# A change to a kernel

A Trainium2 kernel in raw Bass. Each change is traced through the code before it is run; then its result is given, and at the end why.

## The inputs

From the reference program:

~~~python
D_MODEL = 1024
BATCH = 1
SEQ = 256
DEPTH = 1
CHUNK = 64
Q_BLOCK = 128
EPS = 1e-6
MLA_HEADS = 8
QK_NOPE = 64
QK_ROPE = 32
QK_HEAD = QK_NOPE + QK_ROPE
V_HEAD = 64
Q_LORA = 256
KV_LORA = 128
ROPE_THETA = 10000.0
LRU_WIDTH = 1024
LRU_BLOCKS = 8
LRU_BW = LRU_WIDTH // LRU_BLOCKS
CONV_WIDTH = 4
LRU_C = 8.0
PEER_HEADS = 8
N_KEYS = 128
N_EXPERTS = N_KEYS * N_KEYS
PEER_DKEY = 256
PEER_HALF = PEER_DKEY // 2
PEER_TOPK = 16
TOKEN_BLOCK = 128
IN_COLS = Q_LORA + KV_LORA + QK_ROPE + 2 * LRU_WIDTH + 2 * D_MODEL
IN_SPLITS = [Q_LORA, Q_LORA + KV_LORA, Q_LORA + KV_LORA + QK_ROPE,
             Q_LORA + KV_LORA + QK_ROPE + LRU_WIDTH,
             Q_LORA + KV_LORA + QK_ROPE + 2 * LRU_WIDTH]
N_HEADS_ATTN = 8
HEAD_DIM = 64
ATTN_WIDTH = N_HEADS_ATTN * HEAD_DIM
MOBA_BLOCK = 256
MOBA_TOPK = 3
Q_CHUNK = 32
ROPE_THETA_2 = 500000.0
ROT_DIM = HEAD_DIM // 4
CONV_WIDTH_2 = 512
CONV_K = 3
N_BRANCH = 2
N_GROUPS = 4
EXPERTS_PER_GROUP = 8
TOPK_IN_GROUP = 2
N_MOD = 6
def setup_inputs(seed=0):
    out = dict(first_inputs(seed))
    for name, value in second_inputs(seed + 1).items():
        if name != "x":
            out[name + "_2"] = value
    return out
def setup_inputs(seed=0):
    import zlib
    import numpy as np
    out = dict(_drawn_inputs(seed))
    spreads = {}
    factors = {'norm1_g': 6.223,
     'q_a_norm_g': 8.0,
     'kv_a_norm_g': 8.0,
     'q_norm_g': 8.0,
     'k_norm_g': 8.0,
     'conv_b': 4.096,
     'b_rg': 8.0,
     'b_ig': 7.972,
     'norm2_g': 15.865,
     'g_norm1_2': 5.715,
     'g_norm2_2': 28.944,
     'g_q_2': 64.0,
     'g_k_2': 64.0,
     'conv_b_2': 64.0,
     'b_rg_2': 64.0,
     'b_re_2': 64.0}
    for name, (base, spread) in spreads.items():
        noise = np.random.default_rng([zlib.crc32(name.encode()), seed]).standard_normal(out[name].shape)
        drawn = base * np.exp(spread * noise) if base else spread * noise
        out[name] = __import__('jax').numpy.asarray(drawn.astype(out[name].dtype))
    for name, factor in factors.items():
        out[name] = (out[name] * factor).astype(out[name].dtype)
    return out
~~~

## The kernel

This version passes the check below. Parts that the changes do not touch are left out, as marked.

~~~python
import math
from contextlib import ExitStack
import numpy as np
import concourse.bass as bass
from concourse import mybir
from concourse.alu_op_type import AluOpType as ALU
F32 = mybir.dt.float32
I32 = mybir.dt.int32
U32 = mybir.dt.uint32
ACT = mybir.ActivationFunctionType
AX = mybir.AxisListType
P = 128
T = 256
TT = T // P
D = 1024
DC = D // P
# ... lines 17 to 23 left out
PH = 8
NKEY = 128
TOPK = 16
NEXP = 32
# ... lines 28 to 30 left out
OVER = 16
NSLOT = 6
SLAB = 4096
NROW = 8
NPAIR = TT * PH
# ... lines 36 to 88 left out
def constants():
# ... lines 90 to 92 left out
    parts.append(("ident", (p == j)))
    parts.append(("ones", np.ones((P, P))))
    parts.append(("before", (p < j)))
# ... lines 96 to 98 left out
    parts.append(("bound1", np.concatenate([chunked, full, chunked], 1)))
    parts.append(("bound2", np.concatenate([causal, full, causal], 1)))
    parts.append(("slot4", np.broadcast_to(np.arange(P) % SLOTS, (P, P))))
# ... lines 102 to 104 left out
    parts.append(("fold", fold))
    parts.append(("iota32", np.broadcast_to(np.arange(32), (P, 32))))
    freq1 = (1.0 / (np.float32(10000.0) ** (np.arange(0, ROT1, 2, dtype=np.float32) / np.float32(ROT1)))).astype(np.float32)
    parts.append(("freq", np.broadcast_to(freq1, (P, 16))))
    freq2 = (np.float32(500000.0) ** (-np.arange(0, ROT2, 2, dtype=np.float32) / np.float32(ROT2))).astype(np.float32)
    ang = (np.arange(T, dtype=np.float32)[:, None] * freq2[None, :]).astype(np.float32).reshape(TT, P, 8).transpose(1, 0, 2)
    parts.append(("cos2", np.cos(ang.astype(np.float64)).reshape(P, 16)))
    parts.append(("sin2", np.sin(ang.astype(np.float64)).reshape(P, 16)))
# ... lines 113 to 116 left out
    return where, np.ascontiguousarray(np.concatenate([np.asarray(a, np.float32) for _, a in parts], 1))
def attention_plan(tag, fill):
    out = [(f"{tag}qT{i}", "A" if i % 2 else "D", []) for i in range(8)]
    out.append((f"{tag}S0", "D", []))
    for h in range(HEADS):
        if h + 1 < HEADS:
            out.append((f"{tag}S{h + 1}", "D", []))
        if h < HEADS - 1:
            out += fill.get(h, [])
        if h == 4:
            out.append((f"{tag}O0", "D", []))
        out.append((f"{tag}PT{h}", "A", []))
        if h == 5:
            out.append((f"{tag}AT0", "A", []))
# ... lines 131 to 133 left out
def first_fill():
    fill = {h: [(f"mg{4 + h}", "A", [f"in_mg{2 + h // 2}"] if h % 2 else [])] for h in range(4)}
    for i, h in enumerate((4, 5, 6, 7)):
# ... lines 137 to 143 left out
def make_plan():
    pl = [("ss1", "D", []), ("cq", "D", []), ("ckr", "D", ["in_small"]), ("lx0", "D", []), ("sscq", "D", [])]
# ... lines 146 to 155 left out
    pl += [("pq0", "A", []), ("ht0", "A", []), ("ht1", "A", []), ("sc0", "A", []), ("ht2", "A", []), ("ht3", "A", [])]
    for h in range(1, PH):
        pl += [(f"pq{h}", "A", [f"w_query{h // 2}"] if h % 2 else []), (f"sc{h}", "A", ["keys"] if h == PH - 1 else [])]
# ... lines 159 to 170 left out
    pl += [("rt0", "D", []), ("rt1", "D", [])] + [(f"hu{i}", "A", []) for i in range(4)]
    pl += [("pos", "D", []), ("cnt", "D", [])]
    return pl
def bank_plan(plan):
    banks, turn = [], 0
    tail = {"rt0": 4, "rt1": 5, "hu0": 0, "hu1": 1, "hu2": 2, "hu3": 3, "pos": 7, "cnt": 6}
    for name, _, _ in plan:
        if name in tail:
            banks.append(tail[name])
        elif name[:2] in ("ht", "acc"[:2]) and name[-1] in "0123" and name[:-1] in ("ht", "acc"):
            banks.append(int(name[-1]))
        elif name[:2] in ("pq", "sc") and name[2:].isdigit():
            banks.append(4 + turn % 4)
            turn += 1
        else:
            banks.append(len(banks) % 8)
    before, last = [], {}
    for n, b in enumerate(banks):
        before.append(last.get(b))
        last[b] = n
# ... lines 191 to 195 left out
def program(nc, g, out, ctx):
# ... lines 197 to 199 left out
    NCST = max(b for _, b in CST.values())
    def sb(name, shape, dt=F32):
        return ctx.enter_context(nc.sbuf_tensor(name, shape, dt))
    def sem(name):
        return ctx.enter_context(nc.semaphore(name))
    slabs = sb("weight_slabs", [P, NSLOT, SLAB])
    rows = sb("gathered_rows", [P, 4, 2 * D])
    xT = sb("xT", [P, DC, T])
    hT = sb("hT", [P, DC, T])
    cols = sb("columns", [P, NCOL])
    rowv = sb("row_vectors", [P, NROWV])
    cst = sb("constants_sb", [P, NCST])
    mod = sb("modulation", [P, 2, 48])
    amul = sb("amul", [P, 4, DC])
    crow = sb("silu_c_rows", [P, D])
# ... lines 215 to 222 left out
    zero = sb("zero", [P, P])[:, :]
    posf = sb("positions_f32", [P, TT])
    work = sb("work", [P, 10324])
    def view(at, n, pat=None, **kw):
        a = work[:, at:at + n]
        return a.rearrange(pat, **kw) if pat else a
    rows_flat = rows[:, :, :].rearrange("p a b -> p (a b)")
    def slot_view(q):
        return slabs[:, q, :] if q < NSLOT else rows_flat[:, 4096 * (NSLOT + 1 - q):4096 * (NSLOT + 2 - q)]
    def C(name, n=None):
        a, b = COL[name]
        return cols[:, a:b] if n is None else cols[:, a + n:a + n + 1]
    def K(name):
        a, b = CST[name]
        return cst[:, a:b]
# ... lines 238 to 241 left out
    ps = [ctx.enter_context(nc.psum_tensor(f"bank{i}", [P, 512], F32)) for i in range(8)]
    PLAN = make_plan()
    INDEX = {name: n for n, (name, _, _) in enumerate(PLAN)}
    BANK, BEFORE = bank_plan(PLAN)
    def evacs(engine, last_index):
        return sum(1 for _, e, _ in PLAN[:last_index + 1] if e == engine)
    chunk_ready = sem("chunk_ready")
    emptied = {"A": sem("chunk_emptied_by_scalar"), "D": sem("chunk_emptied_by_vector")}
    def bank(name):
        return ps[BANK[INDEX[name]]]
    def wait_emptied(eng, name):
        n = INDEX[name]
        e = PLAN[n][1]
        eng.wait_ge(emptied[e], evacs(e, n))
    NORMS = {n: i + 1 for i, n in enumerate(("n1", "lora", "aqk", "n2", "n3", "bqk", "n4"))}
    def cols_of(w, a, b):
        return w[:, a:b].rearrange("(c p) n -> p c n", p=P)
    def slab3(c, n):
        return lambda s: s[:, 0:c * n].rearrange("p (c n) -> p c n", n=n)
    SL = slabs_layout()
    slot_of = {}
    for n, entry in enumerate(SL):
        slot_of[entry[0]] = n % NSLOT
# ... lines 265 to 267 left out
    late = late[late.index("in2_0"):]
    for n, name in enumerate(late):
        slot_of[name] = cycle[n % NSLOT]
    MOE_SLOT = [cycle[(len(late) + q) % NSLOT] for q in range(6)]
    SL += [("moe2_w1", SLAB)] + [(f"moe{e}_{w}", SLAB) for e in range(2) for w in ("w1", "w3", "w2")] + [("moe2_w3", SLAB)]
    A0 = QC + KVC + KRC
    for q in range(6):
        slot_of[f"moe{q // 3}_{('w1', 'w3', 'w2')[q % 3]}"] = MOE_SLOT[q]
    slot_of["moe2_w1"], slot_of["moe2_w3"] = NSLOT, NSLOT + 1
    SLAB_AT = {name: n for n, (name, _) in enumerate(SL)}
    SLOT = [slot_of[name] for name, _ in SL]
    slab_before, last_in = [], {}
    for n, (name, _) in enumerate(SL):
        slab_before.append(last_in.get(SLOT[n]))
        last_in[SLOT[n]] = name
    slab_done = {s: n for n, (_, _, done) in enumerate(PLAN) for s in done}
    loads_of_slot, slab_value = [0] * (NSLOT + 2), []
    for n in range(len(SL)):
# ... lines 286 to 297 stand in the diff
    act_step = sem("act_step")
    zero_ready = sem("zero_ready")
    silu_ready, square_ready = sem("silu_ready"), sem("square_ready")
    var_ready, std_ready = sem("var_ready"), sem("std_ready")
    scaled_ready, h_ready = sem("scaled_ready"), sem("h_ready")
    trig_arg, trig_done = sem("trig_arg"), sem("trig_done")
    lora_sq, lora_ready = sem("lora_squares"), sem("lora_ready")
    lam_exp = sem("lambda_exp")
    lru_const = sem("lru_constants")
    conv_ready = sem("conv_ready")
    gate_val = sem("gate_value")
    decay_ready, decay_sq = sem("decay_ready"), sem("one_minus_a2")
    input_scale = sem("input_scale")
    lru_root = sem("lru_root")
    rec_ready = sem("rec_ready")
    qk_in, qk_square, qk_ready = sem("qk_in"), sem("qk_square"), sem("qk_ready")
    bias_ready, exp_ready = sem("max_ready"), sem("exp_ready")
    y_ready, x_ready, x_part = sem("y_ready"), sem("x_ready"), sem("x_part_ready")
    stored = sem("stored")
# ... lines 317 to 319 left out
    row_in = [sem(f"row{k}_gathered") for k in range(NROW)]
    row_free = [sem(f"row{k}_free") for k in range(NROW)]
# ... lines 322 to 326 left out
    m_pwt, m_w2, m_comb = sem("moe_place_turned"), sem("moe_w2_done"), sem("moe_combined")
    pick_ready, x4_out, xt_out = sem("moe_pick_ready"), sem("moe_x4_out"), sem("moe_xt_out")
    hp_out, silu_out, hid_ready = sem("moe_hp_out"), sem("moe_silu_out"), sem("moe_hidden_ready")
    place_ready, placeT_out = sem("moe_place_ready"), sem("moe_placeT_out")
    y0_out, y1_out = sem("moe_y0_out"), sem("moe_y1_out")
# ... lines 332 to 337 left out
    cq = rows_flat[:, 6400:6912].rearrange("p (c t) -> p c t", c=2)
# ... lines 339 to 365 left out
    sc = view(0, 4096, "p (h n) -> p h n", h=PH)
# ... lines 367 to 370 left out
    hot = view(6400, 512, "p (s k j) -> p s k j", s=2, k=TOPK)
    carrier = view(9188, 1)
    stage = view(6912, 256)
    diag = view(7168, NROW * P, "p (k n) -> p k n", k=NROW)
# ... lines 375 to 382 left out
    eidx = view(8192, NPAIR * TOPK, "p (b n) -> p b n", b=NPAIR).bitcast(I32)
    gsoft = view(8448, NPAIR * TOPK, "p (b n) -> p b n", b=NPAIR)
    gsum = view(8704, 2 * NPAIR, "p (b n) -> p b n", b=NPAIR)
# ... lines 386 to 388 left out
    row_at = [rows[:, k, :] for k in range(4)]
    row_at += [slabs[:, 4 + k // 2, (k % 2) * 2 * D:(k % 2 + 1) * 2 * D] for k in range(4)]
# ... lines 391 to 404 left out
    oh = view(6736, 512, "p (o e) -> p o e", o=OVER)
    oh2 = view(7248, 512, "p (o e) -> p o e", o=OVER)
    oact = view(7760, 16)
    keyb = view(7776, 100, "p (t n) -> p t n", t=TT)
    wb = view(7876, 100, "p (t n) -> p t n", t=TT)
    etabf = view(7976, 52)
    etab = view(8028, 52).bitcast(I32)
    npair_sb = etab[:, 50:51]
    oshift = view(8080, 16)
    gexp4 = view(8096, 8, "p (t n) -> p t n", t=TT)
    cntv = view(8104, 32)
    pick = view(8192, 128, "p (b t s) -> p b t s", b=2, t=TT)
    x4s = view(2816, 512)
    xts = view(3328, 512, "p (b c a s) -> p b c a s", b=2, c=4, a=2)
    hps = view(8320, 512)
    sil = view(8832, 128, "p (c s) -> p c s", c=4)
    hts = view(8960, 128, "p (c s) -> p c s", c=4)
    place = view(2560, 256, "p (t n) -> p t n", t=TT)
# ... lines 423 to 428 stand in the diff
    def _(sp):
        sp.dma_start(crow[:, :], g["c_row"].partition_broadcast(P)).then_inc(c_in, 16)
        for n, (name, words) in enumerate(SL):
            if slab_before[n] in slab_done:
                sp.wait_ge(chunk_ready, slab_done[slab_before[n]] + 1)
            if slab_before[n] in DOTTED:
                sp.wait_ge(dots_done, DOTTED.index(slab_before[n]) + 1)
            if name == "ada1":
                sp.dma_start(xT[:, :, :], g["xT"]).then_inc(x_in, 16)
                sp.dma_start(cst[:, :], g["constants"]).then_inc(consts_in, 16)
                sp.dma_start(cols[:, :], g["columns"]).then_inc(consts_in, 16)
            if name == "in_lx0":
                sp.dma_start(posn[:, :], g["pos"]).then_inc(extras_in, 16)
                sp.dma_start(rowv[:, :], g["rows"].partition_broadcast(P)).then_inc(extras_in, 16)
                sp.dma_start(wroute[:, :, :], g["w_route"]).then_inc(extras_in, 16)
            if name == "bda0":
                sp.wait_ge(dots_done, DOTTED.index("ada11") + 1)
                sp.dma_start(crow[:, :], g["c_row_2"].partition_broadcast(P)).then_inc(c_in, 16)
            if name == "in2_0":
                for k in range(NROW):
                    sp.wait_ge(row_in[k], 16 * NPAIR * TOPK // NROW)
            if name in late[4:6]:
                sp.wait_ge(chunk_ready, INDEX["acc3"] + 1)
            if name == "moe2_w1":
                sp.wait_ge(chunk_ready, INDEX["bS7"] + 1)
            if name == "moe2_w3":
                sp.wait_ge(chunk_ready, INDEX["xp3"] + 1)
            if name.startswith("moe"):
                src = g[f"{name[5:]}_moe"][int(name[3])]
            else:
                src = g["slabs"][n, :, 0:words]
            sp.dma_start(slot_view(SLOT[n])[:, 0:words], src).then_inc(slab_loaded[SLOT[n]], 16)
# ... lines 461 to 483 stand in the diff
            for par in range(2):
                e = sp.value_load(etab[0:1, bass.ds(i * 2 + par, 1)], min_val=0, max_val=NEXP - 1)
                for w in range(3):
                    slot = BLOCK_SLOTS[4 + par][w]
                    sp.wait_ge(m_w2 if w == 2 else m_w13, (i * 2 + par - 1) * (2 if w == 2 else 1))
# ... lines 489 to 497 stand in the diff
            n = INDEX[name]
            if BEFORE[n] is not None:
                wait_emptied(pe, PLAN[BEFORE[n]][0])
            return ps[BANK[n]]
        def slab(name):
            n = SLAB_AT[name]
            pe.wait_ge(slab_loaded[SLOT[n]], slab_value[n])
# ... lines 505 to 510 stand in the diff
                for k in range(nk):
                    if fresh is not None and t == 0:
                        pe.wait_ge(h_ready, DC * fresh + k + 1)
                    last = nc.tensor.matmul(b[:, t * T:(t + 1) * T], w[:, k, f0 + t * P:f0 + (t + 1) * P],
                                            rhs(k) if callable(rhs) else rhs[:, k, :], start=(k == 0), stop=(k == nk - 1))
            done(last)
        def turn4(name, src, ready=None):
            b = begin(name)
            if ready:
                pe.wait_ge(*ready)
            for q in range(4):
                last = nc.tensor.transpose(b[:, q * P:(q + 1) * P], src(q), ident)
            done(last)
        def sum_squares(name, n):
            b = begin(name)
            for k in range(DC):
                if k % 2 == 0:
                    pe.wait_ge(square_ready, 4 * n + k // 2 + 1)
                last = nc.tensor.matmul(b[:, 0:T], ones, sqx[:, k, :], start=(k == 0), stop=(k == DC - 1))
            done(last)
        def attention(tag, hd, nth, fill):
            for i in range(8):
# ... lines 533 to 538 left out
                done(last)
            def scores(h):
# ... lines 541 to 543 left out
                done(nc.tensor.matmul(b[:, P:P + T], q[:, P:T], k, start=True, stop=True))
            wait_emptied(pe, f"{tag}qT6")
            wait_emptied(pe, f"{tag}qT7")
            def weighted(grp):
# ... lines 548 to 557 left out
                done(last)
# ... lines 559 to 562 left out
            for h in range(HEADS):
                if h + 1 < HEADS:
                    scores(h + 1)
                if h < HEADS - 1:
                    fill(h)
                if h == 4:
                    weighted(0)
                b = begin(f"{tag}PT{h}")
                pe.wait_ge(exp_ready, 2 * (HEADS * nth + h + 1))
                for q in range(3):
                    last = nc.tensor.transpose(b[:, q * P:(q + 1) * P], pb[:, h % 2, q * P:(q + 1) * P], ident)
                done(last)
                if h == 5:
                    turn_heads(0)
            fill(HEADS - 1)
            weighted(1)
            fill(HEADS)
            turn_heads(1)
            fill(HEADS + 1)
            wait_emptied(pe, f"{tag}AT1")
# ... lines 583 to 588 stand in the diff
            nc.tensor.matmul(b[:, 0:T], w[:, k, QC:QC + KVC], hT[:, k, :], start=(k == 0), stop=(k == DC - 1))
        for t in range(TT):
            for k in range(DC):
                last = nc.tensor.matmul(b[:, T + t * KRC:T + (t + 1) * KRC], hT[:, k, t * P:(t + 1) * P],
                                        w[:, k, QC + KVC:A0], start=(k == 0), stop=(k == DC - 1))
        done(last)
        feature_pair("lx0", slab3(8, 512)(slab("in_lx0")), 0, hT, DC)
        b = begin("sscq")
        pe.wait_ge(lora_sq, 1)
        nc.tensor.matmul(b[:, 0:T], ones, lsq[:, 0, :], start=True, stop=False)
        nc.tensor.matmul(b[:, 0:T], ones, lsq[:, 1, :], start=False, stop=True)
        done(nc.tensor.matmul(b[:, T:2 * T], ones, lsq[:, 2, :], start=True, stop=True))
        for i in range(1, 4):
            feature_pair(f"lx{i}", slab3(8, 512)(slab(f"in_lx{i // 2}")), T * (i % 2), hT, DC)
        pe.wait_ge(lora_ready, 1)
        s = slab("qkv")
        wq = slab3(2, 768)(s)
        for t in range(TT):
            for i in range(2):
                b = begin(f"qp{t}{i}")
                for k in range(2):
                    last = nc.tensor.matmul(b[:, 0:384], cq[:, k, t * P:(t + 1) * P], wq[:, k, i * 384:(i + 1) * 384],
                                            start=(k == 0), stop=(k == 1))
                done(last)
        for t in range(TT):
            for i in range(2):
                b = begin(f"kv{t}{i}")
                done(nc.tensor.matmul(b[:, :], ckv[:, t * P:(t + 1) * P], s[:, 1536 + i * 512:2048 + i * 512],
                                      start=True, stop=True))
        s = slab("gates")
        for c in range(DC):
# ... lines 620 to 624 left out
            done(last)
        for i in range(4):
            feature_pair(f"lg{i}", slab3(8, 512)(slab(f"in_lg{i // 2}")), T * (i % 2), hT, DC)
        for i in range(4):
            feature_pair(f"mg{i}", slab3(8, 512)(slab(f"in_mg{i // 2}")), T * (i % 2), hT, DC)
        def beside(h):
            if h < 4:
                feature_pair(f"mg{4 + h}", slab3(8, 512)(slab(f"in_mg{2 + h // 2}")), T * (h % 2), hT, DC)
            elif h < HEADS:
                pe.wait_ge(rec_ready, 1)
                feature_pair(f"yl{h - 4}", slab3(8, 512)(slab(f"o_lru{(h - 4) // 2}")), T * (h % 2), gate, DC)
        attention("a", HD1, 0, beside)
        w = slab3(4, 1024)(slab("o_attn"))
# ... lines 638 to 640 left out
        for i in range(4):
            feature_pair(f"xo{i}", slab3(8, 512)(slab(f"w_out{i // 2}")), T * (i % 2), lambda k: yT[k // 2][:, k % 2, :], DC)
        sum_squares("ss2", 1)
        def query(h, a=0, z=2 * DC):
            w = slab3(8, 512)(slab(f"w_query{h // 2}"))
            b = begin(f"pq{h}") if a == 0 else bank(f"pq{h}")
            for q in range(a, z):
                p, k = divmod(q, DC)
                f0 = T * (h % 2) + p * P
                if h == 0 and p == 0:
                    pe.wait_ge(h_ready, DC + k + 1)
                last = nc.tensor.matmul(b[:, p * T:(p + 1) * T], w[:, k, f0:f0 + P], hT[:, k, :], start=(k == 0), stop=(k == DC - 1))
            if z == 2 * DC:
                done(last)
        def key_scores(h):
            keys = slab3(16, P)(slab("keys"))
            wait_emptied(pe, f"pq{h}")
            b = begin(f"sc{h}")
            for t in range(TT):
                for p in range(2):
                    q = 2 * t + p
# ... lines 662 to 667 stand in the diff
            turn4(f"ht{i}", lambda q: hT[:, 4 * half + q, t * P:(t + 1) * P])
        turn_tokens(0)
        turn_tokens(1)
        key_scores(0)
        turn_tokens(2)
        turn_tokens(3)
        query(1)
        key_scores(1)
        pe.wait_ge(zero_ready, 1)
# ... lines 677 to 703 stand in the diff
            b = begin(name)
            for k in range(DC):
                if fresh is not None:
# ... lines 707 to 712 stand in the diff
        for n, kind in enumerate(("zx", "zb")):
            for i in range(2):
                feature_pair(f"{kind}{i}", slab3(8, 512)(slab(f"in2_{3 + n}")), T * i, hT, DC)
        def beside(h):
            if h < 2:
                feature_pair(f"zc{h}", slab3(8, 512)(slab("in2_5")), T * h, hT, DC)
            else:
                feature_pair(f"zg{h - 2}", slab3(8, 512)(slab(f"in2_{6 + (h - 2) // 2}")), T * (h % 2), hT, DC)
        attention("b", HD2, 1, beside)
        w = slab3(4, 1024)(slab("w_pa"))
        for i in range(4):
            feature_pair(f"wa{i}", w, T * i, attT, 4)
        pe.wait_ge(rec_ready, 2)
        w = slab3(4, 1024)(slab("w_pb"))
        for i in range(4):
            feature_pair(f"wb{i}", w, T * i, zb, 4)
        pe.wait_ge(y_ready, 2)
# ... lines 730 to 735 stand in the diff
            for t in range(TT):
                last = nc.tensor.matmul(rt[t][:, 0:NROUTE], hT[:, k, t * P:(t + 1) * P], wroute[:, k, :], start=(k == 0), stop=(k == DC - 1))
                if k == DC - 1:
                    done(last)
# ... lines 740 to 748 stand in the diff
        nc.tensor.matmul(b[:, 0:32], before, assign[:, 0, :], start=True, stop=True)
        nc.tensor.matmul(b[:, 32:64], before, assign[:, 1, :], start=True, stop=False)
        done(nc.tensor.matmul(b[:, 32:64], ones, assign[:, 0, :], start=False, stop=True))
        b = begin("cnt")
        nc.tensor.matmul(b[:, 0:32], ones, assign[:, 0, :], start=True, stop=False)
        done(nc.tensor.matmul(b[:, 0:32], ones, assign[:, 1, :], start=False, stop=True))
        A, B, Cb, Db = ps[4], ps[5], ps[6], ps[7]
        fold = K("fold")
        def pick_tokens(par):
            for half in range(2):
                for t in range(TT):
                    j = 2 * half + t
                    last = nc.tensor.matmul(B[32 * j:32 * j + 32, :], pick[:, par, t, :], htok[:, t, half * 512:(half + 1) * 512],
                                            start=True, stop=True, tile_position=(0, 32 * j))
            last.then_inc(m_x4, 1)
        def fold_x():
            for c in range(4):
                last = nc.tensor.matmul(Db[:, T + 64 * c:T + 64 * c + 64], x4s[:, c * P:(c + 1) * P], fold, start=True, stop=True)
            last.then_inc(m_xt, 1)
        def combine(par):
# ... lines 769 to 775 stand in the diff
        wait_emptied(pe, "pos")
        fold_x()
        wait_emptied(pe, "cnt")
        def expert_block(n1, par, slots, values, first=False):
            s1, s3, s2 = slots
            v1, v3, v2 = values
            ws = [slab3(8, 512)(slot_view(s1)), slab3(8, 512)(slot_view(s3))]
            pe.wait_ge(xt_out, n1)
            pe.wait_ge(y0_out, n1)
            pe.wait_ge(slab_loaded[s1], v1)
            pe.wait_ge(slab_loaded[s3], v3)
            for q in range(4):
                for j in range(4):
                    kc = 2 * q + j % 2
                    last = nc.tensor.matmul(A[32 * j:32 * j + 32, :], xts[:, par, kc % 4, kc // 4, :], ws[j // 2][:, kc, :],
                                            start=(q == 0), stop=(q == 3), tile_position=(0, 32 * j))
            last.then_inc(m_w13, 1)
# ... lines 793 to 799 stand in the diff
            pe.wait_ge(hid_ready, n1)
            for c in range(4):
                last = nc.tensor.matmul(Cb[:, 64 * c:64 * c + 64], hps[:, c * P:(c + 1) * P], fold, start=True, stop=True)
            last.then_inc(m_fold, 1)
            pe.wait_ge(place_ready, n1)
            for t in range(TT):
                last = nc.tensor.transpose(Db[:, t * P:(t + 1) * P], place[:, t, :], ident)
            last.then_inc(m_pwt, 1)
            pe.wait_ge(x4_out, n1 + 1)
# ... lines 809 to 818 stand in the diff
            expert_block(b + 1, b % 2, BLOCK_SLOTS[b], block_value[b], first=b == 0)
        pe.wait_ge(table_ready, 1)
        npair = pe.value_load(npair_sb[0:1, :], min_val=NEXP // 2, max_val=(NEXP + OVER) // 2)
        with pe.Fori(2, npair) as i:
# ... lines 823 to 835 stand in the diff
        def take(name):
            act.wait_ge(chunk_ready, INDEX[name] + 1)
            return bank(name)
        def freed(ins):
            ins.then_inc(emptied["A"], 1)
        steps = [0]
        def link(ins):
            steps[0] += 1
            ins.then_inc(act_step, 1)
            act.wait_ge(act_step, steps[0])
        def root(n, width):
            act.wait_ge(var_ready, n)
            A(std[:, 0:width], var[:, 0:width], ACT.Sqrt).then_inc(std_ready, 1)
        def modulated(n):
            shift = mod[:, n // 2, 24 * (n % 2):24 * (n % 2) + DC]
            for c in range(DC):
                act.wait_ge(scaled_ready, DC * n + c + 1)
                A(hT[:, c, :], hT[:, c, :], ACT.Identity, bias=shift[:, c:c + 1]).then_inc(h_ready, 1)
# ... lines 854 to 864 left out
        def attention_rest(tag, hd, nth, fill):
# ... lines 866 to 871 left out
            def soft_head(h):
                act.wait_ge(bias_ready, HEADS * nth + h + 1)
                for t, (a, z) in enumerate(((0, P), (P, 3 * P))):
# ... lines 875 to 893 left out
        A(crow[:, :], crow[:, :], ACT.Silu).then_inc(silu_ready, 1)
# ... lines 895 to 931 left out
        A(crow[:, :], crow[:, :], ACT.Silu).then_inc(silu_ready, 1)
# ... lines 933 to 935 left out
        def query_out(h):
            if h >= 2:
                act.wait_ge(chunk_ready, INDEX[f"sc{h - 2}"] + 1)
# ... lines 939 to 954 left out
        for m in range(NPAIR):
            act.wait_ge(gate_ready, m + 1)
            for r in range(TOPK):
                n = m * TOPK + r
                k, col = r % NROW, n % 32
                j, h = n % (2 * TOPK), m // 2 + 2
                if h < PH and j == 2 * DC + 2:
                    query_out(h)
                if h < PH and j == 2 * DC + 6:
# ... lines 964 to 967 left out
                if n >= NROW:
                    act.wait_ge(row_free[k], n // NROW)
                A(diag[:, k, :], ident, ACT.Copy, scale=wexp[:, col:col + 1]).then_inc(diag_ready, 1)
            if m + 2 < NPAIR:
# ... lines 972 to 991 left out
        for i in range(4):
            freed(A(htok[:, i // 2, (i % 2) * 512:(i % 2 + 1) * 512], take(f"hu{i}")[:, :], ACT.Copy))
# ... lines 994 to 998 left out
        A(xts[:, 0, :, :, :], ps[7][:, T:2 * T].rearrange("p (c a s) -> p c a s", c=4, a=2), ACT.Copy).then_inc(xt_out, 1)
        def expert_block(n1, par):
            act.wait_ge(m_w13, n1)
            A(hps[:, :], ps[4][:, :], ACT.Copy).then_inc(hp_out, 1)
            act.wait_ge(m_fold, n1)
            act.wait_ge(hid_ready, n1)
            A(sil[:, :, :], ps[6][:, 0:T].rearrange("p (c a s) -> p c a s", c=4, a=2)[:, :, 0, :], ACT.Silu)\
                .then_inc(silu_out, 1)
            act.wait_ge(m_xt, n1 + 1)
            A(xts[:, 1 - par, :, :, :], ps[7][:, T:2 * T].rearrange("p (c a s) -> p c a s", c=4, a=2), ACT.Copy)\
                .then_inc(xt_out, 1)
            A(placeT[:, par, :], ps[7][:, 0:T], ACT.Copy).then_inc(placeT_out, 1)
            act.wait_ge(m_w2, n1 * 2 - 1)
            A(y4s[:, par, 0:512], ps[4][:, :], ACT.Copy).then_inc(y0_out, 1)
# ... lines 1013 to 1015 left out
        npair = act.value_load(npair_sb[0:1, :], min_val=NEXP // 2, max_val=(NEXP + OVER) // 2)
        with act.Fori(2, npair) as i:
# ... lines 1018 to 1020 left out
    def _(pool):
        for m in range(NPAIR):
            pool.wait_ge(index_ready, m + 1)
            for r in range(TOPK):
                n = m * TOPK + r
                k = r % NROW
                if n == 4:
                    pool.wait_ge(chunk_ready, INDEX["pq1"] + 1)
                if n >= NROW:
                    pool.wait_ge(row_free[k], n // NROW)
                nc.gpsimd.indirect_dma_start(
                    out=row_at[k], out_offset=None, in_=g["expert_uv"],
                    in_offset=bass.IndirectOffsetOnAxis(ap=eidx[:, m, r:r + 1], axis=0)).then_inc(row_in[k], 16)
    @block.vector
    def _(dve):
# ... lines 1036 to 1041 left out
        def take(name):
            dve.wait_ge(chunk_ready, INDEX[name] + 1)
            return bank(name)
        def freed(name, ins):
            ins.then_inc(emptied["D"], 1)
            dve.wait_ge(emptied["D"], evacs("D", INDEX[name]))
# ... lines 1048 to 1062 left out
        def scaled(n):
            for c in range(DC):
                V.scalar_tensor_tensor(out=hT[:, c, :], in0=xT[:, c, :], scalar=amul[:, n, c:c + 1], in1=rst[:, 0:T],
# ... lines 1066 to 1071 left out
        def slab_dots(name):
            n = SLAB_AT[name]
            b, at = (0, 4 * int(name[3:])) if name[0] == "a" else (1, 4 * int(name[3:]))
            dve.wait_ge(silu_ready, 1 + b)
            dve.wait_ge(slab_loaded[SLOT[n]], slab_value[n])
            for q in range(4):
                w = slabs[:, SLOT[n], q * D:(q + 1) * D]
                ins = V.tensor_tensor_reduce(out=w, in0=w, in1=crow[:, :], scale=1.0, scalar=0.0, op0=ALU.mult, op1=ALU.add,
                                             accum_out=mod[:, b, at + q:at + q + 1])
            ins.then_inc(dots_done, 1)
            dve.wait_ge(dots_done, DOTTED.index(name) + 1)
# ... lines 1083 to 1095 left out
        def qk_norm(tag, hd, nth, t, r0, half, cos, sin, gq, gk):
# ... lines 1097 to 1100 left out
            t1, t2 = qk[:, :, r0:r0 + half], qk[:, :, r0 + half:r0 + 2 * half]
            cb = cos.unsqueeze(1).to_broadcast([P, 16, half])
            sb_ = sin.unsqueeze(1).to_broadcast([P, 16, half])
            rt = [r[:, 0:16 * half].rearrange("p (h d) -> p h d", h=16) for r in rot]
# ... lines 1105 to 1149 left out
        def residual(name, b, i):
            bk = take(f"{name}{i}")
            for q in range(2):
                c = 2 * i + q
                ins = V.scalar_tensor_tensor(out=xT[:, c, :], in0=bk[:, q * T:(q + 1) * T], scalar=mod[:, b, 16 + c:17 + c],
# ... lines 1155 to 1157 left out
        V.memset(zero, 0.0).then_inc(zero_ready, 1)
# ... lines 1159 to 1211 left out
        freed("cq", V.tensor_copy(cq[:, :, :], pair(take("cq"))))
# ... lines 1213 to 1215 left out
        link(V.tensor_tensor(lsq[:, 0:2, :], cq[:, :, :], cq[:, :, :], ALU.mult))
# ... lines 1217 to 1236 left out
        for k in range(2):
            V.scalar_tensor_tensor(out=cq[:, k, :], in0=cq[:, k, :], scalar=C("q_a_norm_g", k), in1=rst[:, 0:T],
# ... lines 1239 to 1252 left out
        def recurrence_gate(c):
            dve.wait_ge(emptied["A"], evacs("A", INDEX[f"lr{c}"]))
# ... lines 1255 to 1298 left out
        def route(m, part):
            n = [0 if part == 0 else 7]
            def then(ins, plain=False):
# ... lines 1302 to 1304 left out
                if plain:
                    V.tensor_copy(carrier, zero[:, 0:1])
            def top16(lists):
                for half in range(2):
                    a, z = 8 * half, 8 * half + 8
# ... lines 1310 to 1312 left out
                    then(ins, plain=half == 0)
                    if half == 0:
# ... lines 1315 to 1325 left out
            then(V.tensor_tensor(cand.rearrange("p (a b) -> p a b", a=TOPK),
                                 stop_[:, 0, :].unsqueeze(2).to_broadcast([P, TOPK, TOPK]),
                                 stop_[:, 1, :].unsqueeze(1).to_broadcast([P, TOPK, TOPK]), ALU.add), plain=True)
            assert n[0] == 7, n[0]
        def second_half(m, then, top16):
            top16([(best, bpos, cand)])
            V.tensor_tensor(gsoft[:, m, :], best, best[:, 0:1].to_broadcast([P, TOPK]), ALU.subtract).then_inc(best_ready, 1)
# ... lines 1333 to 1335 left out
            for q in range(2):
                ins = V.tensor_tensor(hot[:, q, :, :], bhalff[:, q, :].unsqueeze(2).to_broadcast([P, TOPK, TOPK]),
                                      K("iota32")[:, 0:TOPK].unsqueeze(1).to_broadcast([P, TOPK, TOPK]), ALU.is_equal)
            then(ins)
            for q in range(2):
                ins = V.tensor_tensor(hot[:, q, :, :], hot[:, q, :, :], itopf[:, q, :].unsqueeze(1).to_broadcast([P, TOPK, TOPK]), ALU.mult)
# ... lines 1342 to 1350 left out
        def row_dot(m, r):
            n = m * TOPK + r
            k, col = r % NROW, n % 32
            dve.wait_ge(row_in[k], (n // NROW + 1) * 16)
            V.tensor_tensor_reduce(out=row_at[k][:, 0:D], in0=row_at[k][:, 0:D], in1=htok[:, m % 2, :], scale=1.0, scalar=0.0,
# ... lines 1356 to 1364 left out
        for m in range(NPAIR):
            for r in range(TOPK):
                if r == 4 and m + 2 < NPAIR:
# ... lines 1368 to 1370 left out
                if r == 12 and m + 2 < NPAIR:
                    route(m + 2, 1)
                row_dot(m, r)
            if 0 < m < NPAIR - 1:
# ... lines 1375 to 1432 left out
        for s in (y0_out, y1_out, placeT_out, hid_ready, m_pwt):
# ... lines 1434 to 1472 left out
        V.tensor_copy(x4s, ps[5][:, :]).then_inc(x4_out, 1)
# ... lines 1474 to 1509 left out
        def expert_block(n1, par, here, ahead):
# ... lines 1511 to 1513 left out
            ins.then_inc(place_ready, 1)
            dve.wait_ge(m_x4, n1 + 1)
            V.tensor_copy(x4s, ps[5][:, :]).then_inc(x4_out, 1)
            dve.wait_ge(silu_out, n1)
            V.tensor_tensor(hts[:, :, :], sil[:, :, :], ps[6][:, 0:T].rearrange("p (c a s) -> p c a s", c=4, a=2)[:, :, 1, :], ALU.mult)\
                .then_inc(hid_ready, 1)
            pick_of(par, ahead)
            dve.wait_ge(m_w2, n1 * 2)
            V.tensor_copy(y4s[:, par, 512:D], ps[5][:, :]).then_inc(y1_out, 1)
        expert_block(1, 0, slice(0, 1), slice(2, 3))
        overflow_experts()
        expert_block(2, 1, slice(1, 2), slice(3, 4))
        overflow_table()
        overflow_keys(0)
        expert_block(3, 0, slice(2, 3), slice(4, 5))
        overflow_keys(1)
        V.nop().then_inc(table_ready, 1)
        expert_block(4, 1, slice(3, 4), slice(5, 6))
        npair = dve.value_load(npair_sb[0:1, :], min_val=NEXP // 2, max_val=(NEXP + OVER) // 2)
# ... lines 1533 to 1543 stand in the diff
    a = {k: np.asarray(v) for k, v in inputs.items()}
    def per_partition(v):
        return v.reshape(-1, P).T
    COL, NCOL = columns_layout()
    columns = np.zeros((P, NCOL), np.float32)
    for name, (lo, hi) in COL.items():
        v = a[name].reshape(-1)
        columns[:, lo:hi] = per_partition(v)
    ROW, NROWV = rows_layout()
    rowv = np.zeros((NROWV,), np.float32)
    for name, (lo, hi) in ROW.items():
        rowv[lo:hi] = -BIG if name == "gap" else a[name].reshape(-1)
    arrays = {
        "xT": a["x"][0].T.reshape(DC, P, T).transpose(1, 0, 2),
        "columns": columns,
        "rows": rowv,
        "constants": constants()[1],
        "pos": a["positions"][0].reshape(TT, P).T,
        "w_route": np.concatenate([a["w_rg_2"][0], np.zeros((D, 4), np.float32), a["w_re_2"][0]], axis=1).reshape(DC, P, NROUTE).transpose(1, 0, 2),
# ... lines 1563 to 1567 left out
    for n, (name, words) in enumerate(layout):
        arrays["slabs"][n, :, 0:words] = slab_of(a, name)
    for name in ("w1", "w3", "w2"):
# ... lines 1571 to 1581 left out
~~~

## The check

Each version is built for the chip and then run in the instruction-level simulator with its race detector on. The run must end, and the outputs must be finite and agree with the reference within bounds. A version can fail by a data race, a semaphore race, a deadlock, NaN or inf, wrong values, a read of memory that it has not written, or a refusal by the build. The simulator fills memory that was never written with NaN and refuses most reads of bytes that still belong to an earlier tile. The race detector takes semaphore waits and drains, with what follows from them, as order. Queue order serves between TensorE's matmuls and transposes, except in the row-tile case below; on another engine it does not order a compute instruction's write after an earlier compute instruction's read, whatever the distance. It also counts as data races, when nothing orders them, two engines on one PSUM bank and 32-partition quadrant, reads included; two matmuls from different row tiles of one tiling mode into one bank and quadrant; and two Pool instructions in which different Q7 cores both read or both write the same 16 partitions, the cores being counted from each operand's start partition. A wait on an engine's compute instruction covers its earlier compute instructions. Most reads of SBUF or PSUM bytes last written under another tensor's name are refused, padding included.

## Change 1, to the kernel above

~~~diff
--- before.py
+++ after.py
@@ -286,12 +286,13 @@
         loads_of_slot[SLOT[n]] += 16
         slab_value.append(loads_of_slot[SLOT[n]])
     m0, m1, m2, m3, m4, m5 = MOE_SLOT
-    BLOCK_SLOTS = [(m0, m1, m2), (m3, m4, m5), (NSLOT, NSLOT + 1, m0), (m1, m2, m3), (m4, m5, m0), (m1, m2, m3)]
-    block_value = [[slab_value[SLAB_AT[f"moe{b}_{w}"]] if b < 2 or (b == 2 and w != "w2") else loads_of_slot[BLOCK_SLOTS[b][q]] + 16
-                    for q, w in enumerate(("w1", "w3", "w2"))] for b in range(4)]
-    pair_base = [max(block_value[b][q] for b in range(4) for q in range(3) if BLOCK_SLOTS[b][q] == m) for m in range(NSLOT)]
+    BLOCK_SLOTS = [(m0, m1, m2), (m3, m4, m5), (NSLOT, NSLOT + 1, NSLOT + 2), (m0, m1, m2), (m3, m4, m5), (m0, m1, m2)]
+    block_value = [[slab_value[SLAB_AT[f"moe{b}_{w}"]] for w in ("w1", "w3", "w2")] for b in range(2)]
+    block_value.append([16, 16, 48])
+    block_value.append([loads_of_slot[m] + 16 for m in (m0, m1, m2)])
+    pair_base = [loads_of_slot[m] + (16 if m in (m0, m1, m2) else 0) for m in range(NSLOT)]
     DOTTED = [f"ada{i}" for i in range(12)] + [f"bda{i}" for i in range(12)]
-    slab_loaded = [sem(f"slab{i}_loaded") for i in range(NSLOT + 2)]
+    slab_loaded = [sem(f"slab{i}_loaded") for i in range(NSLOT + 3)]
     x_in, consts_in, extras_in = sem("x_in"), sem("consts_in"), sem("extras_in")
     c_in, dots_done = sem("c_row_in"), sem("slab_dots_done")
     dve_step = sem("dve_step")
@@ -423,6 +424,11 @@
     placeT = view(2048, 512, "p (b n) -> p b n", b=2)
     y4s = view(0, 2048, "p (b n) -> p b n", b=2)
     outT = hT[:, :, :]
+    hT_flat = hT[:, :, :].rearrange("p c t -> p (c t)")
+    def w2_part(slot, j):
+        if slot < NSLOT + 2:
+            return slot_view(slot)[:, j * D:(j + 1) * D]
+        return (hT_flat[:, 0:D], hT_flat[:, D:2 * D], crow[:, :], view(9088, D))[j]
     ROUTE = 18
     block = ctx.enter_context(nc.Block())
     @block.sync
@@ -461,23 +467,25 @@
         def load(b, w, slot):
             name = ("w1_moe", "w3_moe", "w2_moe")[w]
             sp.dma_start(slabs[:, slot, :], g[name][b]).then_inc(slab_loaded[slot], 16)
+        sp.wait_ge(chunk_ready, INDEX["hu3"] + 1)
+        sp.dma_start(hT_flat, g["w2_moe"][2][:, 0:2 * D]).then_inc(slab_loaded[NSLOT + 2], 16)
+        sp.dma_start(w2_part(NSLOT + 2, 2), g["w2_moe"][2][:, 2 * D:3 * D]).then_inc(slab_loaded[NSLOT + 2], 16)
+        sp.dma_start(w2_part(NSLOT + 2, 3), g["w2_moe"][2][:, 3 * D:4 * D]).then_inc(slab_loaded[NSLOT + 2], 16)
         sp.wait_ge(m_w13, 1)
-        load(2, 2, m0)
-        load(3, 0, m1)
+        load(3, 0, m0)
+        load(3, 1, m1)
         sp.wait_ge(m_w2, 2)
-        load(3, 1, m2)
+        load(3, 2, m2)
         sp.wait_ge(m_w13, 2)
-        load(3, 2, m3)
-        load(4, 0, m4)
+        load(4, 0, m3)
+        load(4, 1, m4)
         sp.wait_ge(m_w2, 4)
-        load(4, 1, m5)
-        sp.wait_ge(m_w2, 6)
-        load(4, 2, m0)
+        load(4, 2, m5)
         sp.wait_ge(m_w13, 4)
-        load(5, 0, m1)
-        load(5, 1, m2)
+        load(5, 0, m0)
+        load(5, 1, m1)
         sp.wait_ge(m_w2, 8)
-        load(5, 2, m3)
+        load(5, 2, m2)
         sp.wait_ge(table_ready, 1)
         npair = sp.value_load(npair_sb[0:1, :], min_val=NEXP // 2, max_val=(NEXP + OVER) // 2)
         with sp.Fori(3, npair) as i:
@@ -489,9 +497,10 @@
                     name = ("w1_moe", "w3_moe", "w2_moe")[w]
                     src = g[name][bass.ds(e, 1)].rearrange("o p n -> p (o n)")
                     sp.dma_start(slabs[:, slot, :], src).then_inc(slab_loaded[slot], 16)
-        sp.wait_ge(x_ready, 1)
-        sp.dma_start(out, outT[:, :, :]).then_inc(stored, 16)
-        sp.wait_ge(stored, 16)
+        for i in range(4):
+            sp.wait_ge(x_ready, i + 1)
+            sp.dma_start(out[:, 2 * i:2 * i + 2, :], outT[:, 2 * i:2 * i + 2, :]).then_inc(stored, 16)
+        sp.wait_ge(stored, 64)
     @block.tensor
     def _(pe):
         def begin(name):
@@ -505,6 +514,12 @@
             return slabs[:, SLOT[n], :]
         def done(ins):
             ins.then_inc(chunk_ready, 1)
+        def keep_running(name, count):
+            n = INDEX[name]
+            if BEFORE[n] is not None:
+                wait_emptied(pe, PLAN[BEFORE[n]][0])
+            for _ in range(count):
+                nc.tensor.matmul(ps[BANK[n]][:, :], zero, cst[:, 0:512], start=True, stop=True)
         def feature_pair(name, w, f0, rhs, nk, fresh=None):
             b = begin(name)
             for t in range(2):
@@ -583,6 +598,8 @@
         pe.wait_ge(consts_in, 32)
         sum_squares("ss1", 0)
         w = slab3(8, A0)(slab("in_small"))
+        pe.wait_ge(dots_done, 3)
+        keep_running("cq", 3)
         feature_pair("cq", w, 0, hT, DC, fresh=0)
         b = begin("ckr")
         for k in range(DC):
@@ -662,6 +679,7 @@
                     last = nc.tensor.matmul(b[:, q * P:(q + 1) * P], qT[:, h % 2, p * T + t * P:p * T + (t + 1) * P],
                                             keys[:, 2 * h + p, :], start=True, stop=True)
             done(last)
+        keep_running("pq0", 4)
         query(0)
         def turn_tokens(i):
             t, half = divmod(i, 2)
@@ -677,27 +695,24 @@
         for i in range(4):
             wait_emptied(pe, f"ht{i}")
             nc.tensor.matmul(ps[i][:, :], zero, cst[:, 0:512], start=True, stop=False)
-        def expert_row(t, k, n):
+        def expert_row(t, k, n, closing=False):
             pe.wait_ge(diag_ready, n)
             for c in range(DC):
                 last = nc.tensor.matmul(ps[c // 2][:, (c % 2) * T + t * P:(c % 2) * T + (t + 1) * P],
-                                        row_at[k][:, D + c * P:D + (c + 1) * P], diag[:, k, :], start=False, stop=False)
-            last.then_inc(row_free[k], 1)
-        for m in range(2 * (PH - 2)):
+                                        row_at[k][:, D + c * P:D + (c + 1) * P], diag[:, k, :], start=False, stop=closing and c % 2 == 1)
+                if closing and c % 2:
+                    done(last)
+            if not closing:
+                last.then_inc(row_free[k], 1)
+        for m in range(NPAIR):
             for r in range(TOPK):
                 n = m * TOPK + r
-                expert_row(m % 2, r % NROW, n + 1)
-                j = n % (2 * TOPK)
-                if j < 2 * DC:
-                    query(m // 2 + 2, j, j + 1)
-                elif j == 2 * DC + 3:
-                    key_scores(m // 2 + 2)
-        with pe.Fori(PH - 2, PH) as i:
-            for t in range(TT):
-                for r in range(TOPK):
-                    expert_row(t, r % NROW, i * (TT * TOPK) + (t * TOPK + r + 1))
-        for i in range(4):
-            done(nc.tensor.matmul(ps[i][:, :], zero, cst[:, 0:512], start=False, stop=True))
+                expert_row(m % 2, r % NROW, n + 1, closing=n == NPAIR * TOPK - 1)
+                h, j = m // 2 + 2, n % (2 * TOPK)
+                if h < PH and j < 2 * DC:
+                    query(h, j, j + 1)
+                elif h < PH and j == 2 * DC + 3:
+                    key_scores(h)
         sum_squares("ss3", 2)
         def token_tile(name, slab_name, t, fresh=None):
             w = slab3(8, 512)(slab(slab_name))
@@ -707,6 +722,7 @@
                     pe.wait_ge(h_ready, DC * fresh + k + 1)
                 last = nc.tensor.matmul(b[:, :], hT[:, k, t * P:(t + 1) * P], w[:, k, :], start=(k == 0), stop=(k == DC - 1))
             done(last)
+        keep_running("zq0", 4)
         for n, kind in enumerate(("zq", "zk", "zv")):
             for t in range(TT):
                 token_tile(f"{kind}{t}", f"in2_{n}", t, fresh=2 if n == 0 and t == 0 else None)
@@ -730,6 +746,7 @@
         for i in range(4):
             feature_pair(f"xp{i}", slab3(8, 512)(slab(f"w_o_2{i // 2}")), T * (i % 2), lambda k: yT[k // 2][:, k % 2, :], DC)
         sum_squares("ss4", 3)
+        keep_running("rt0", 6)
         rt = [begin(f"rt{t}") for t in range(TT)]
         for k in range(DC):
             pe.wait_ge(h_ready, 24 + k + 1)
@@ -740,9 +757,6 @@
         for i in range(4):
             t, half = divmod(i, 2)
             turn4(f"hu{i}", lambda q, t=t, half=half: hT[:, 4 * half + q, t * P:(t + 1) * P])
-        for c in range(4):
-            wait_emptied(pe, f"hu{c}")
-            nc.tensor.matmul(ps[c][:, :], zero, cst[:, 0:512], start=True, stop=False)
         pe.wait_ge(assign_ready, 1)
         b = begin("pos")
         before = K("before")
@@ -769,7 +783,8 @@
             for c in range(DC):
                 last = nc.tensor.matmul(ps[c // 2][:, (c % 2) * T:(c % 2 + 1) * T], y4s[:, par, c * P:(c + 1) * P],
                                         placeT[:, par, :], start=False, stop=False)
-            last.then_inc(m_comb, 1)
+        for c in range(4):
+            wait_emptied(pe, f"hu{c}")
         pe.wait_ge(pick_ready, 1)
         pick_tokens(0)
         pe.wait_ge(x4_out, 1)
@@ -793,7 +808,10 @@
             pe.wait_ge(pick_ready, n1 + 1)
             pe.wait_ge(y1_out, n1)
             pick_tokens(1 - par)
-            if not first:
+            if first:
+                for c in range(4):
+                    nc.tensor.matmul(ps[c][:, :], zero, cst[:, 0:512], start=True, stop=False)
+            else:
                 pe.wait_ge(placeT_out, n1)
                 combine(1 - par)
             pe.wait_ge(hp_out, n1)
@@ -809,10 +827,9 @@
             fold_x()
             pe.wait_ge(hid_ready, n1 + 1)
             pe.wait_ge(slab_loaded[s2], v2)
-            w2 = slab3(4, 1024)(slot_view(s2))
             for half, bk in enumerate((A, B)):
                 for j in range(4):
-                    last = nc.tensor.matmul(bk[32 * j:32 * j + 32, :], hts[:, j, :], w2[:, j, half * 512:(half + 1) * 512],
+                    last = nc.tensor.matmul(bk[32 * j:32 * j + 32, :], hts[:, j, :], w2_part(s2, j)[:, half * 512:(half + 1) * 512],
                                             start=True, stop=True, tile_position=(0, 32 * j))
                 last.then_inc(m_w2, 1)
         for b in range(4):
@@ -823,13 +840,15 @@
             for par in range(2):
                 slots = BLOCK_SLOTS[4 + par]
                 expert_block(i * 2 + (par + 1), par, slots, [i * 16 + (pair_base[q] - 16) for q in slots])
+        pe.wait_ge(placeT_out, npair * 2 + 1)
         pe.wait_ge(y0_out, npair * 2 + 1)
-        pe.wait_ge(y1_out, npair * 2 + 1)
-        pe.wait_ge(placeT_out, npair * 2 + 1)
-        combine(1)
-        for c in range(4):
-            last = nc.tensor.matmul(ps[c][:, :], zero, cst[:, 0:512], start=False, stop=True)
-        last.then_inc(m_comb, 1)
+        for c in range(DC):
+            if c == 4:
+                pe.wait_ge(y1_out, npair * 2 + 1)
+            last = nc.tensor.matmul(ps[c // 2][:, (c % 2) * T:(c % 2 + 1) * T], y4s[:, 1, c * P:(c + 1) * P], placeT[:, 1, :],
+                                    start=False, stop=c % 2 == 1)
+            if c % 2:
+                last.then_inc(m_comb, 1)
     @block.scalar
     def _(act):
         A = nc.scalar.activation
@@ -1533,11 +1552,12 @@
         with dve.Fori(2, npair) as i:
             for par in range(2):
                 expert_block(i * 2 + (par + 1), par, bass.ds(i * 2 + par, 1), bass.ds(i * 2 + (par + 2), 1))
-        dve.wait_ge(m_comb, npair * 2 + 1)
         for c in range(DC):
+            dve.wait_ge(m_comb, c // 2 + 1)
             ins = V.scalar_tensor_tensor(out=outT[:, c, :], in0=ps[c // 2][:, (c % 2) * T:(c % 2 + 1) * T], scalar=mod[:, 1, 40 + c:41 + c],
                                          in1=xT[:, c, :], op0=ALU.mult, op1=ALU.add)
-        ins.then_inc(x_ready, 1)
+            if c % 2:
+                ins.then_inc(x_ready, 1)
 def kernel(**inputs):
     import concourse.bacc as bacc
     from concourse.bass_utils import run_bass_kernel_spmd
~~~

### Trace

**Step 1, the hunks in order.**
- Slots: `BLOCK_SLOTS` becomes a clean rotation, block 2's w2 gets virtual slot 8 (`NSLOT + 2`), and `block_value`, `pair_base` and `slab_loaded` follow.
- `w2_part`: slot 8 is hT words 0:1024 and 1024:2048, `crow`, and work 9088:10112.
- SP: three loads into slot 8 after `hu3`; the loads of blocks 3 to 5 are re-slotted; the final store is split in four.
- PE: `keep_running` before cq, pq0, zq0 and rt0.
- PE: the expert rows are unrolled to 16×16, with the last row closing banks 0 to 3.
- PE: the zeroing of banks 0 to 3 moves into the first expert block, and `combine` loses its `m_comb` increment.
- PE tail and DVE tail: per-bank `m_comb` and `x_ready`.

**Step 2, slot rotation.** Do any weights get overwritten early?
- SP after `m_w13 >= 1` loads block 3's w1 and w3 into m0 and m1. Block 0 read its w1 and w3 there, and they are finished at that value.
- `m_w2 >= 2` is both halves of block 0's w2, so m2 is free.
- `m_w13 >= 2` frees m3 and m4 of block 1; `m_w2 >= 4` frees m5.
- `m_w13 >= 4` is block 3 (m0, m1), and `m_w2 >= 8` frees m2.
- In the loop, i=3, par=0 loads m3, m4, m5 for block 6. Their last user is block 4, n1=5. The waits are `i * 2 + par - 1` = 5 and, for w2, 10. For par=1 they are 6 and 12, block 5. At i=npair-1 the same distance of two blocks holds.

**Step 3, load counts.** Let L be `loads_of_slot[m]`. Block 3 waits L+16 on m0, m1 and m2.
- PE loop, i=2, par=0: 32 + L − 16 = L+16 on m3, whose first extra load is block 4's.
- par=1: 32 + (L+16) − 16 = L+32 on m0, loaded for block 3 and again for block 5.
- i=3 adds 16 to each, which matches one load per slot per trip.
- Block 2 waits 16, 16 and 48. Slots 6 and 7 each carry one load; slot 8 gets three DMAs of 16, and 48 is their complete sum, so no partial value is used.

**Step 4, contents of slot 8.** hT is 8×256 = 2048 words, so `[:, 0:2 * D]` fits; the other two pieces are 1024 each. The old `slab3(4, 1024)` row j was words j·1024 onward, which is what `w2_part` gives, both for slot 8 and through `slot_view`. The view at 9088 ends at 10112 of 10324. hts is 8960 to 9088 and so touches but does not overlap.

**Step 5, who else uses those bytes?** hT: the rt matmuls and hu transposes are the printed PE readers, and `chunk_ready` at `hu3` + 1 covers all earlier PE instructions. Writers of hT (DVE `scaled`, then ACT `modulated`) precede through `h_ready`. crow: its reader is `slab_dots`, through bda11, and SP has waited on `dots_done` for the reused slots; ACT's Silu precedes those dots. Work: `carrier` at 9188 lies inside the new view, yet the only printed write is in `route`, long ordered by later DVE to PE waits. The lines naming other work views and the DVE routing scratch after rt are left out; no printed view reaches past 9088 in that phase.

**Step 6, outT over hT.** DVE writes outT at the end while block 2's w2 sat in hT. DVE waits `m_comb`, whose increments come after every PE read of block 2. Closed.

**Step 7, `keep_running`.** Is `zero` written before the cq call? The `zero_ready` wait is later. But PE waits `dots_done >= 3`, and the DVE memset of zero is the printed head of the DVE work, ahead of the dots, so that wait covers it. `consts_in, 32` covers cst. Deadlock? cq's `h_ready` needs shift and scale (16 columns, four dots of four) anyway, and ss1 is already issued, so waiting for three dots adds no cycle. cq has bank 1 with no predecessor. pq0, zq0 and rt0 wait for the bank's former chunk, as the immediately following `begin` does. The real group starts with `start=True`, so the zeros do not add. All writers are PE, without row tiles.

**Step 8, unrolled rows.** m=0: h=2; m=11: h=7; m=12: h=8, so no query. n=255 is m=15, t=1, k=7, waiting `diag_ready` 256. Its c=1,3,5,7 matmuls issue `done` for acc0 to acc3, four increments, as before. `row_free[7]` loses its 32nd increment; printed waits ask at most 255//8 = 31. SP's late slabs wait for acc3, after the last read of row 7 in slab 5.

**Step 9, earlier acc0.** acc0 is now announced while PE may still read row 7 and diag[:,7] (work 8064 to 8192). The bank itself is finished: c=0 and c=1 are its last writes. Whether the squares buffer filled after acc0 overlaps that diag is in left-out lines; the printed residual writes xT only.

**Step 10, open groups.** `stop` now lands only on the last quarter or half of a bank. On trn2 `last_mm` acts as flag 0, as the Trainium skill's PSUM page says, so the values stand; start bits come from the full-bank zero matmul.

**Step 11, moved zeroing.** Removed with the old loop were the waits on hu0 to hu3; they reappear before `pick_tokens(0)`, which reads htok written by those ACT copies. The zero matmuls run in block 0 before the first `combine` (block 1), and only hu used banks 0 to 3 in between.

**Step 12, lost `m_comb` increments.** Does anything rely on them to reuse placeT or y4s? ACT at block n1 writes placeT[par] after `m_xt >= n1 + 1`, issued by PE in block n1, while the earlier reader is the combine of block n1−1. y4s waits `m_w2` of block n1 likewise on ACT and DVE. No printed mid-loop wait uses `m_comb`.

**Step 13, tail.** The last block is 2·npair−1, odd, so index 1 is right. Chunks c<4 need ACT's half (`y0_out`), c≥4 DVE's half (`y1_out`). `m_comb` reaches 1 to 4 and DVE waits c//2+1, reading bank c//2 while PE works in a later bank. `x_ready` i+1 follows c=2i+1 and covers c=2i. The store slices match, and `stored` reaches 64.

**Step 14, weighing.** The riskiest new access is the early DMA into hT, crow and work 9088 onward; `sp.wait_ge(chunk_ready, INDEX["hu3"] + 1)` closes the hT part, and the dots waits close crow. What remains is unseen aliasing in the work buffer, in steps 5 and 9, with no printed line against it. The forecast is a pass.

Verdict before the run: it passes the check (chance of passing: 80 in 100).

### Result

The version passed the check. It also gave the right result on a Trainium2 chip.

## Why change 1 passed

A near version failed with a data race:

~~~text
PsumBankConflict: PSUM bank conflict (core 0): DVE READ(bank0) and the earlier PE WRITE(bank0) both use PSUM bank 0, partitions 0-31, and nothing orders them: the earlier instruction is PE instruction #4887 and engine DVE is only synchronized with PE instructions through #4886.
Prior Instruction I-4825 :  PE Matmult out=[dt.float32@bank0_set+256:[[512, 128], [1, 256]]] in=[dt.float32@work_set+2304:[[10324, 128], [1, 256]], dt.float32@work_set+1152:[[10324, 128], [1, 128]]] start_tensor_calc=False stop_tensor_calc=True tile_size=(128, 128) tile_position=(0, 0)  update:S[moe_combined]++1
[cut]
~~~

From that version to this one:

~~~diff
--- before.py
+++ after.py
@@ -846,6 +846,8 @@
             if c == 4:
                 pe.wait_ge(y1_out, npair * 2 + 1)
-            nc.tensor.matmul(ps[c // 2][:, (c % 2) * T:(c % 2 + 1) * T], y4s[:, 1, c * P:(c + 1) * P], placeT[:, 1, :],
-                             start=False, stop=c % 2 == 1).then_inc(m_comb, 1)
+            last = nc.tensor.matmul(ps[c // 2][:, (c % 2) * T:(c % 2 + 1) * T], y4s[:, 1, c * P:(c + 1) * P], placeT[:, 1, :],
+                                    start=False, stop=c % 2 == 1)
+            if c % 2:
+                last.then_inc(m_comb, 1)
     @block.scalar
     def _(act):
@@ -1552,5 +1554,5 @@
                 expert_block(i * 2 + (par + 1), par, bass.ds(i * 2 + par, 1), bass.ds(i * 2 + (par + 2), 1))
         for c in range(DC):
-            dve.wait_ge(m_comb, c + 1)
+            dve.wait_ge(m_comb, c // 2 + 1)
             ins = V.scalar_tensor_tensor(out=outT[:, c, :], in0=ps[c // 2][:, (c % 2) * T:(c % 2 + 1) * T], scalar=mod[:, 1, 40 + c:41 + c],
                                          in1=xT[:, c, :], op0=ALU.mult, op1=ALU.add)
~~~

The tail is where this could most easily have broken, because DVE now starts reading PSUM before PE has finished the last combine. Each bank holds two chunks, written as `ps[c // 2][:, (c % 2) * T:(c % 2 + 1) * T]`. The passing code increments `m_comb` only under `if c % 2:`, on the bank's last matmul. DVE waits `dve.wait_ge(m_comb, c // 2 + 1)`, so PE has left bank `c // 2` before DVE reads either half of it. `combine` lost its increment, so the count ends at 4.

The near version incremented after every matmul and DVE waited `c + 1`. At value 1 only chunk 0 was finished. The message shows the PE matmul writing `bank0_set+256` with `stop_tensor_calc=True`, which is chunk 1. DVE read bank 0 while synchronized only through PE #4886, and that write was #4887. The bytes differ but the bank and quadrant are shared.

The deciding rule, that two engines on one bank and quadrant must be ordered, is in the message and also in the Trainium skill's PSUM page. That page says such overlap raises `PSUM_COLLISION` on trn2. The near version on the chip: not run.

The trace in hindsight. Step 13 decided it: "reading bank c//2 while PE works in a later bank", with `m_comb` reaching 1 to 4. That is exactly what the near version lacked. Step 14 ranked the DMA into hT, crow and work 9088 to 10112 as riskiest, while the near failure lay in the tail.

Step 7 rested on unprinted lines, since the calls of `slab_dots` are left out. So did the doubts of step 5 (other work views) and step 9 (diag words 8064 to 8192 still being read when acc0 is announced). Step 12 could not see all of DVE's `expert_block`. The pass settles these for the simulator, and the separate chip run gave the right result.

To carry over. When a final PSUM drain is split so that one engine reads while TensorE still writes, check that each semaphore value marks the last write to a whole bank, not to a column range within it.
